# A change to a kernel

A Trainium2 kernel in Tile. Each change is traced through the code before it is run; then its result is given, and at the end why.

## The inputs

From the reference program:

~~~python
D_MODEL = 1024
BATCH = 1
SEQ = 1024
DEPTH = 1
N_MIXERS = 2
D_FF = 4 * D_MODEL
EPS = 1e-6
GLA_HEADS = 4
GLA_DK = D_MODEL // 2
GLA_DV = D_MODEL
GLA_HEAD_K = GLA_DK // GLA_HEADS
GLA_HEAD_V = GLA_DV // GLA_HEADS
GLA_GATE_RANK = 16
GLA_GATE_NORM = 16.0
GLA_CHUNK = 64
GLA_IN = 2 * GLA_DK + 2 * GLA_DV + GLA_GATE_RANK
FOX_HEADS = 16
FOX_HEAD_DIM = D_MODEL // FOX_HEADS
FOX_BLOCK = 128
FOX_IN = 3 * D_MODEL + FOX_HEADS + D_MODEL
kernel_name = "gla_fox_interleaved_hybrid"
_drawn_inputs = setup_inputs
def setup_inputs(seed: int = 0) -> dict:
    key = jax.random.key(seed)
    ks = jax.random.split(key, 24)
    f32 = jnp.float32
    nrm = lambda k, shape, fan_in: jax.random.normal(k, shape, f32) * (fan_in ** -0.5)
    gain = lambda k, n: 1.0 + 0.05 * jax.random.normal(k, (n,), f32)
    return {
        "x": jax.random.normal(ks[0], (BATCH, SEQ, D_MODEL), f32),
        "l0_norm_mix": gain(ks[1], D_MODEL),
        "l0_w_in": nrm(ks[2], (D_MODEL, GLA_IN), D_MODEL),
        "l0_w_gk_up": nrm(ks[3], (GLA_GATE_RANK, GLA_DK), GLA_GATE_RANK),
        "l0_b_gk": 0.1 * jax.random.normal(ks[4], (GLA_DK,), f32),
        "l0_g_onorm": gain(ks[5], GLA_HEAD_V),
        "l0_w_out": nrm(ks[6], (GLA_DV, D_MODEL), GLA_DV),
        "l0_norm_ffn": gain(ks[7], D_MODEL),
        "l0_w_ff1": nrm(ks[8], (D_MODEL, D_FF), D_MODEL),
        "l0_w_ff2": nrm(ks[9], (D_FF, D_MODEL), D_FF),
        "l1_norm_mix": gain(ks[10], D_MODEL),
        "l1_w_in": nrm(ks[11], (D_MODEL, FOX_IN), D_MODEL),
        "l1_b_f": jax.random.uniform(ks[12], (FOX_HEADS,), f32, 1.0, 5.0),
        "l1_g_q": gain(ks[13], FOX_HEAD_DIM),
        "l1_g_k": gain(ks[14], FOX_HEAD_DIM),
        "l1_w_out": nrm(ks[15], (D_MODEL, D_MODEL), D_MODEL),
        "l1_norm_ffn": gain(ks[16], D_MODEL),
        "l1_w_ff1": nrm(ks[17], (D_MODEL, D_FF), D_MODEL),
        "l1_w_ff2": nrm(ks[18], (D_FF, D_MODEL), D_FF),
        "final_norm": gain(ks[19], D_MODEL),
    }
def setup_inputs(seed=0):
    import zlib
    import numpy as np
    out = dict(_drawn_inputs(seed))
    spreads = {}
    factors = {}
    for name, (base, spread) in spreads.items():
        noise = np.random.default_rng([zlib.crc32(name.encode()), seed]).standard_normal(out[name].shape)
        drawn = base * np.exp(spread * noise) if base else spread * noise
        out[name] = __import__('jax').numpy.asarray(drawn.astype(out[name].dtype))
    for name, factor in factors.items():
        out[name] = (out[name] * factor).astype(out[name].dtype)
    return out
~~~

## The kernel

This version passes the check below.

~~~python
from contextlib import ExitStack
import concourse.bass as bass
import concourse.tile as tile
from concourse import mybir
from concourse._compat import with_exitstack
from concourse.masks import make_identity
F32 = mybir.dt.float32
F32R = mybir.dt.float32r
BF16 = mybir.dt.bfloat16
U16 = mybir.dt.uint16
I32 = mybir.dt.int32
AF = mybir.ActivationFunctionType
ALU = mybir.AluOpType
P = 128
T = 1024
D = 1024
KT = D // P
TT = T // P
H = 4
DV = 256
FF = 4096
NF = FF // P
EPS = 1e-6
GN = 1.0 / 16.0
QS = 128.0 ** -0.5
MID = 63
LEVELS = (64, 32, 16, 8, 4, 2, 1)
RANGE = 960.0
def order_after(tc, inst, other, wait=True):
    kind = mybir.DependencyClass.Sync if wait else mybir.DependencyClass.NoSync
    tc.add_manual_dep(inst.ins, other.ins.name, mybir.DependencyInfo(kind, mybir.DependencyReason.DATA),
                      reason="order of phases")
@with_exitstack
def hybrid_trunk(ctx: ExitStack, tc: tile.TileContext, x, xT, w_head, w_r, w_gk, w_up,
                 w_out, w_ff1, w_ff2, vecs, g_fin, out):
    nc = tc.nc
    act, dve, pe, pool = nc.scalar, nc.vector, nc.tensor, nc.gpsimd
    sb = ctx.enter_context(tc.tile_pool(name="sb", bufs=1))
    ps = ctx.enter_context(tc.tile_pool(name="ps", bufs=1, space=bass.MemoryType.PSUM))
    act.preload_act_table_set("natural_log_exp_and_others")
    BUFS = dict(big=4, raw=2, w8=3, v8=2, qk=5, og=8, L=2, t4=3, at=1, t2=1, c4=2,
                S=1, Shl=1, on=2, wup=1, st=8, mm=3, gl=5)
    SHAPE = dict(big=[P, 8, 512], raw=[P, 1024], w8=[P, 2, 1024], v8=[P, 2, 1024], qk=[P, 1024],
                 og=[P, 1024], L=[P, 2, 512], t4=[P, 2, 512], at=[P, 512], t2=[P, 2, 512],
                 c4=[P, 1024], S=[P, DV], Shl=[P, 2, DV], on=[P, DV], wup=[P, 512], st=[P, 8],
                 mm=[P, 512], gl=[P, 512])
    count = [0]
    def new(tag, dtype=F32):
        count[0] += 1
        pool_ = ps if tag in ("mm", "gl") else sb
        return pool_.tile(SHAPE[tag], dtype, tag=tag, bufs=BUFS[tag], name=f"{tag}{count[0]}")
    def f32(ap):
        return ap.bitcast(F32)
    def flat(ap):
        return ap.rearrange("p a b -> p (a b)")
    def mm(o, w, m, start, stop):
        pe.matmul(o, w, m, start=start, stop=stop)
    def mm3(o, whi, wlo, mhi, mlo, start, stop):
        mm(o, whi, mhi, start, False)
        mm(o, whi, mlo, False, False)
        mm(o, wlo, mhi, False, stop)
    def split(hi, lo, src):
        act.activation(hi, src, AF.Copy)
        dve.tensor_tensor(lo, src, f32(hi), op=ALU.subtract)
    vec = sb.tile([P, 30], F32, name="vec")
    nc.scalar.dma_start(vec[:, 0:22], vecs)
    g_mix, b_gk, g_on, g_ffn = vec[:, 0:8], vec[:, 8:12], vec[:, 12:14], vec[:, 14:22]
    one, eps, nb_gk = vec[:, 22:23], vec[:, 23:24], vec[:, 24:28]
    pool.memset(one, 1.0)
    pool.memset(eps, EPS)
    pool.tensor_scalar(nb_gk, b_gk, -1.0, None, op0=ALU.mult)
    ident = sb.tile([P, P], F32, name="ident")
    make_identity(nc, ident)
    ones = sb.tile([P, P], F32, name="ones")
    pool.memset(ones, 1.0)
    cmask = sb.tile([P, 1, P], F32, name="cmask")
    pool.memset(cmask, 1.0)
    pool.affine_select(cmask[:, 0, :], cmask[:, 0, :], [[1, P]], ALU.is_ge, 0.0, base=0, channel_multiplier=-1)
    top = sb.tile([P, 8 * H], F32, name="top")
    def rstd_of(y, ss, n, cnt):
        m, t = new("st")[:, 0:n], new("st")[:, 0:n]
        act.activation(y, ss, AF.Ln, scale=1.0 / cnt, bias=eps)
        act.activation(y, y, AF.Exp, scale=-0.5)
        dve.tensor_scalar(m, ss, -0.5 / cnt, -0.5 * EPS, op0=ALU.mult, op1=ALU.add)
        if n == 1:
            dve.scalar_tensor_tensor(t, y, y, m, op0=ALU.mult, op1=ALU.mult)
        else:
            dve.tensor_tensor(t, y, y, op=ALU.mult)
            dve.tensor_tensor(t, t, m, op=ALU.mult)
        dve.scalar_tensor_tensor(y, t, 1.5, y, op0=ALU.add, op1=ALU.mult)
    def bc(ap, shape):
        return ap.to_broadcast(shape)
    dma = {}
    def unit(src, tag="w8", cuts=1):
        raw = new("raw")
        hl = new(tag, F32R)
        with tc.high_priority():
            n = 1024 // cuts
            for c in range(cuts):
                cs = slice(c * n, (c + 1) * n)
                dma["unit"] = nc.sync.dma_start(raw[:, cs], src[:, cs])
                split(hl[:, 0, cs], hl[:, 1, cs], raw[:, cs])
        return hl
    def run(general):
        stat = {n: sb.tile([P, w], F32, tag=n, bufs=1, name=f"{n}{int(general)}")
                for n, w in dict(ss1=8, rstd1=8, ss2=8, rstd2=8, ss3=16, rstd3=8).items()}
        ss1, rstd1, ss2, rstd2, ss3, rstd3 = (stat[n] for n in ("ss1", "rstd1", "ss2", "rstd2", "ss3", "rstd3"))
        xs = [[new("big", F32R) for hl in range(2)] for hf in range(2)]
        def X(hf, hl, kt):
            return xs[hf][hl][:, kt, :]
        def xtok(t, hl, kt):
            return xs[t // 4][hl][:, kt, (t % 4) * P:(t % 4) * P + P]
        xraw = {}
        def load_x(kt, halves):
            if 0 in halves:
                xraw[kt] = new("og")
            raw = xraw[kt]
            g = g_mix[:, kt:kt + 1]
            for hf in halves:
                r = raw[:, hf * 512:(hf + 1) * 512]
                d = None
                if kt == 0:
                    d = nc.sync.dma_start(r, xT[kt * P:(kt + 1) * P, hf * 512:(hf + 1) * 512])
                elif hf == 0:
                    d = nc.sync.dma_start(raw, xT[kt * P:(kt + 1) * P, :])
                if d is not None and "unit" in dma:
                    order_after(tc, d, dma["unit"], wait=False)
                dve.tensor_scalar(X(hf, 0, kt), r, g, None, op0=ALU.mult)
                dve.scalar_tensor_tensor(X(hf, 1, kt), r, g, f32(X(hf, 0, kt)), op0=ALU.mult, op1=ALU.subtract)
        pq = [new("mm") for _ in range(2)]
        pk = [new("mm"), new("gl")]
        pv = [new("gl") for _ in range(4)]
        rbc = new("c4")
        def qk_part(kt, w, hf):
            for o, c0 in ((pq, 0), (pk, P)):
                mm3(o[hf], w[0][:, c0:c0 + P], w[1][:, c0:c0 + P], X(hf, 0, kt), X(hf, 1, kt), kt == 0, kt == KT - 1)
        def v_part(kt, w, hf):
            for t in range(4 * hf, 4 * hf + 4):
                o = pv[t // 2][:, (t % 2) * DV:(t % 2) * DV + DV]
                mm3(o, xtok(t, 0, kt), xtok(t, 1, kt), w[0][:, 256:512], w[1][:, 256:512],
                    kt == 0 and t % 2 == 0, kt == KT - 1 and t % 2 == 1)
        def token_rms():
            for t in range(TT):
                xr = new("og")
                nc.sync.dma_start(xr, x[t * P:(t + 1) * P, :])
                act.activation(xr, xr, AF.Square, accum_out=ss1[:, t:t + 1])
            rstd_of(rstd1, ss1, 8, D)
        def spread_rms():
            dg = new("t2")
            for hf in range(2):
                pb = new("gl")
                for c in range(4):
                    cs = slice(c * P, c * P + P)
                    dve.tensor_scalar(dg[:, hf, cs], ident, rstd1[:, hf * 4 + c:hf * 4 + c + 1], None, op0=ALU.mult)
                    mm(pb[:, cs], ones, dg[:, hf, cs], True, True)
                act.activation(rbc[:, hf * 512:(hf + 1) * 512], pb, AF.Copy)
        u = None
        for kt in range(KT):
            if kt == 0:
                with tc.high_priority():
                    load_x(0, (0,))
                u = unit(w_head[0, 0], cuts=2)
                with tc.high_priority():
                    load_x(0, (1,))
            else:
                if kt % 2 == 0:
                    u = unit(w_head[0, kt // 2])
                load_x(kt, (0, 1))
            w = [u[:, hl, (kt % 2) * 512:(kt % 2) * 512 + 512] for hl in range(2)]
            if kt == KT - 1:
                token_rms()
                v_part(kt, w, 0)
                v_part(kt, w, 1)
                qk_part(kt, w, 0)
            else:
                qk_part(kt, w, 0)
                v_part(kt, w, 0)
                qk_part(kt, w, 1)
                v_part(kt, w, 1)
        def half(hf):
            return slice(hf * 512, hf * 512 + 512)
        def evac_q(dst, hf, p_, scale):
            if scale is None:
                dve.tensor_tensor(dst[:, half(hf)], p_, rbc[:, half(hf)], op=ALU.mult)
            else:
                dve.scalar_tensor_tensor(dst[:, half(hf)], p_, scale, rbc[:, half(hf)], op0=ALU.mult, op1=ALU.mult)
        def new_v(h, hf):
            if hf == 1 and h in (1, 2):
                return [new("og", F32R), new("og", F32R)]
            t = new("v8", F32R)
            return [t[:, 0, :], t[:, 1, :]]
        def evac_v(v8, t, p_):
            c = t % 4
            dst = [w[:, c * DV:(c + 1) * DV] for w in v8]
            act.activation(dst[0], p_, AF.Copy, scale=rstd1[:, t:t + 1])
            dve.scalar_tensor_tensor(dst[1], p_, rstd1[:, t:t + 1], f32(dst[0]), op0=ALU.mult, op1=ALU.subtract)
        q, k, A, v, og = {}, {}, {}, {}, {}
        for hf in range(2):
            v[0, hf] = new_v(0, hf)
            for t in range(4 * hf, 4 * hf + 4):
                evac_v(v[0, hf], t, pv[t // 2][:, (t % 2) * DV:(t % 2) * DV + DV])
        spread_rms()
        qk_part(KT - 1, w, 1)
        q[0], k[0] = new("qk"), new("qk")
        for hf in range(2):
            evac_q(q[0], hf, pq[hf], QS)
            evac_q(k[0], hf, pk[hf], None)
        wgr = new("og")
        nc.sync.dma_start(wgr[:, 0:128], w_gk)
        wgs = new("og", F32R)
        wgr3 = wgr[:, 0:128].rearrange("p (k r) -> p k r", r=16)
        wgs5 = wgs.rearrange("p (k g b r) -> p k g b r", k=8, g=4, b=2)
        for g in range(4):
            split(wgs5[:, :, g, 0, :], wgs5[:, :, g, 1, :], wgr3)
        wur = new("og")
        for g in range(8):
            nc.sync.dma_start(wur[g * 16:(g + 1) * 16, 0:512], w_up)
        wus = new("wup", F32R)
        act.activation(wus, wur[:, 0:512], AF.Copy)
        for r0 in (32, 96):
            rs = slice(r0, r0 + 32)
            dve.tensor_tensor(wus[rs, :], wur[rs, 0:512], f32(wus[rs, :]), op=ALU.subtract)
        gk = new("c4", F32R)
        for hf in range(2):
            pg = new("gl")
            for kt in range(KT):
                for hl in range(2):
                    mm(pg, wgs[:, kt * P:(kt + 1) * P], X(hf, hl, kt), kt == 0 and hl == 0, kt == KT - 1 and hl == 1)
            tg = new("t2")[:, 0, :]
            dve.tensor_tensor(tg, pg, rbc[:, half(hf)], op=ALU.mult)
            act.activation(gk[:, half(hf)], tg, AF.Copy)
            dve.tensor_tensor(gk[64:128, half(hf)], tg[64:128, :], f32(gk[64:128, half(hf)]), op=ALU.subtract)
        ops = {}
        state = {}
        def gate(h, hf):
            if hf == 0:
                A[h] = new("qk")
            zp = new("gl")
            mm(zp, wus[:, h * P:(h + 1) * P], gk[:, half(hf)], True, True)
            lr = new("t2")
            l, r = lr[:, 0, :], lr[:, 1, :]
            act.activation(l, zp, AF.Abs, bias=b_gk[:, h:h + 1])
            act.activation(l, l, AF.Exp, scale=-1.0)
            act.activation(l, l, AF.Ln, bias=one)
            act.activation(r, zp, AF.Relu, scale=-1.0, bias=nb_gk[:, h:h + 1])
            dve.tensor_tensor(r, r, l, op=ALU.add)
            ah = A[h][:, half(hf)]
            for c in range(4):
                cs = slice(c * P, c * P + P)
                dve.tensor_tensor_scan(ah[:, cs], ones, r[:, cs], 0.0, op0=ALU.mult, op1=ALU.add)
        def chunks(ap):
            return ap.rearrange("p (c t) -> p c t", t=P)
        def prep_fast(h, hf):
            a = chunks(A[h][:, half(hf)])
            L = new("L")
            lq, lk = L[:, 0, :], L[:, 1, :]
            dve.tensor_tensor(chunks(lq), a, bc(a[:, :, MID:MID + 1], [P, 4, P]), op=ALU.subtract)
            act.activation(lk, lq, AF.Exp, scale=GN)
            act.activation(lq, lq, AF.Exp, scale=-GN)
            e = state[h, hf] = new("st")
            e3 = e.rearrange("p (b c) -> p b c", b=2)
            act.activation(e3[:, 0, :].unsqueeze(2), a[:, :, MID:MID + 1], AF.Exp, scale=-GN)
            pool.tensor_copy(e3[:, 1, :].unsqueeze(2), chunks(lq)[:, :, P - 1:P])
            pool.tensor_copy(top[:, 8 * h + 4 * hf:8 * h + 4 * hf + 4].unsqueeze(2), a[:, :, P - 1:P])
            dve.tensor_tensor(lq, lq, q[h][:, half(hf)], op=ALU.mult)
            dve.tensor_tensor(lk, lk, k[h][:, half(hf)], op=ALU.mult)
            ops[h, hf] = lq, lk
        def scores_fast(h, hf):
            lq, lk = ops[h, hf]
            dp = new("gl")
            for c in range(4):
                cs = slice(c * P, c * P + P)
                mm(dp[:, cs], lk[:, cs], lq[:, cs], True, True)
            at = new("at")
            dve.tensor_tensor(chunks(at), chunks(dp), bc(cmask, [P, 4, P]), op=ALU.mult)
            finish_prep(h, hf, at, lq, lk)
        def finish_prep(h, hf, at, lq, lk):
            ah, qb, kd = (new("t4", F32R) for _ in range(3))
            split(ah[:, 0, :], ah[:, 1, :], at)
            split(qb[:, 0, :], qb[:, 1, :], lq)
            kp = new("gl")
            for c in range(4):
                cs = slice(c * P, c * P + P)
                pe.transpose(kp[:, cs], lk[:, cs], ident)
            split(kd[:, 0, :], kd[:, 1, :], kp)
            ops[h, hf] = ah, qb, kd
        def prep_general(h, hf):
            a = A[h][:, half(hf)]
            qh, kh = q[h][:, half(hf)], k[h][:, half(hf)]
            at = new("at")
            pool.memset(at, 0.0)
            dp = new("gl")
            for c in range(4):
                cs = slice(c * P, c * P + P)
                mm(dp[:, cs], kh[:, cs], qh[:, cs], True, True)
            dve.copy_predicated(chunks(at), bc(ident.bitcast(I32).unsqueeze(1), [P, 4, P]), chunks(dp))
            for s in LEVELS:
                nb = 64 // s
                L = new("L")
                lq, lk = L[:, 0, :], L[:, 1, :]
                a3 = a.rearrange("p (n t) -> p n t", t=2 * s)
                d3 = lq.rearrange("p (n t) -> p n t", t=2 * s)
                q3 = qh.rearrange("p (n t) -> p n t", t=2 * s)
                dve.tensor_tensor(d3, a3, bc(a3[:, :, s - 1:s], [P, 4 * nb, 2 * s]), op=ALU.subtract)
                act.activation(d3[:, :, s:], d3[:, :, s:], AF.Exp, scale=-GN)
                act.activation(d3[:, :, :s], d3[:, :, :s], AF.Exp, scale=GN)
                dve.tensor_tensor(lk, lq, kh, op=ALU.mult)
                dve.tensor_tensor(d3[:, :, s:], d3[:, :, s:], q3[:, :, s:], op=ALU.mult)
                lp = new("gl")
                for c in range(4):
                    mm(lp[:, c * 64:(c + 1) * 64], lk[:, c * P:(c + 1) * P], d3[:, c * nb:(c + 1) * nb, s:], True, True)
                a4 = at.rearrange("p (c n t) -> p c n t", c=4, t=2 * s)[:, :, :, s:]
                m4 = bc(level_mask[s].bitcast(U16).rearrange("p o (n t) -> p o n t", t=s), [P, 4, nb, s])
                dve.copy_predicated(a4, m4, lp[:, 0:256].rearrange("p (c n t) -> p c n t", c=4, t=s))
            L = new("L")
            lq, lk = L[:, 0, :], L[:, 1, :]
            act.activation(lq, a, AF.Exp, scale=-GN)
            e = state[h, hf] = new("st")
            e3 = e.rearrange("p (b c) -> p b c", b=2)
            pool.memset(e3[:, 0, :], 1.0)
            pool.tensor_copy(e3[:, 1, :].unsqueeze(2), chunks(lq)[:, :, P - 1:P])
            dve.tensor_tensor(lq, lq, qh, op=ALU.mult)
            dve.tensor_tensor(chunks(lk), chunks(a), bc(chunks(a)[:, :, P - 1:P], [P, 4, P]), op=ALU.subtract)
            act.activation(lk, lk, AF.Exp, scale=GN)
            dve.tensor_tensor(lk, lk, kh, op=ALU.mult)
            finish_prep(h, hf, at, lq, lk)
        def chunk(h, c):
            hf, cc = c // 4, c % 4
            (ah, qb, kd), v8 = ops[h, hf], v[h, hf]
            ks = slice(cc * P, cc * P + P)
            vs = slice(cc * DV, cc * DV + DV)
            o = new("gl")[:, 0:DV]
            S = state.get((h, "S"))
            if c < TT - 1:
                s_ = new("gl")[:, 0:DV]
                mm3(s_, kd[:, 0, ks], kd[:, 1, ks], v8[0][:, vs], v8[1][:, vs], True, True)
                e = state[h, hf].rearrange("p (b c) -> p b c", b=2)
                if general:
                    g_here, g_next = e[:, 1, cc:cc + 1], None
                else:
                    en = state[h, (c + 1) // 4].rearrange("p (b c) -> p b c", b=2)
                    g_here, g_next = state.get((h, "g")), new("st")[:, 0:1]
                    pool.tensor_tensor(g_next, e[:, 1, cc:cc + 1], en[:, 0, (c + 1) % 4:(c + 1) % 4 + 1], op=ALU.mult)
                    state[h, "g"] = g_next
                with tc.high_priority():
                    if c == 0:
                        state[h, "Z"] = new("S")
                        dve.tensor_copy(state[h, "Z"], s_)
                    else:
                        dve.scalar_tensor_tensor(state[h, "Z"], state[h, "Z"], g_here, s_, op0=ALU.mult, op1=ALU.add)
                    Sn = state[h, "S"] = new("Shl", F32R)
                    Z = state[h, "Z"]
                    if general:
                        split(Sn[:, 0, :], Sn[:, 1, :], Z)
                    else:
                        act.activation(Sn[:, 0, :], Z, AF.Copy, scale=g_next)
                        dve.scalar_tensor_tensor(Sn[:, 1, :], Z, g_next, f32(Sn[:, 0, :]),
                                                 op0=ALU.mult, op1=ALU.subtract)
            mm3(o, ah[:, 0, ks], ah[:, 1, ks], v8[0][:, vs], v8[1][:, vs], True, c == 0)
            if c > 0:
                mm3(o, qb[:, 0, ks], qb[:, 1, ks], S[:, 0, :], S[:, 1, :], False, True)
            if c == 0:
                og[2 * h], og[2 * h + 1] = new("og"), new("og")
            ss = new("st")
            on = ops["on", c % 2] = new("on")
            act.activation(on, o, AF.Square, accum_out=ss[:, 0:1])
            rstd_of(ss[:, 1:2], ss[:, 0:1], 1, DV)
            act.activation(on, o, AF.Copy, scale=ss[:, 1:2])
        def chunk_out(h, c):
            on = ops["on", c % 2]
            tp = new("gl")
            for j in range(2):
                pe.transpose(tp[:, j * P:(j + 1) * P], on[:, j * P:(j + 1) * P], ident)
            for j in range(2):
                act.activation(og[2 * h + j][:, c * P:(c + 1) * P], tp[:, j * P:(j + 1) * P], AF.Copy,
                               scale=g_on[:, j:j + 1])
        def proj(box, u, hf, part):
            if part == 0:
                box["p"] = new("mm")
            for kt in range(4 * part, 4 * part + 4):
                ws = slice(kt * P, (kt + 1) * P)
                mm3(box["p"], u[:, 0, ws], u[:, 1, ws], X(hf, 0, kt), X(hf, 1, kt), kt == 0, kt == KT - 1)
            return box["p"]
        def q_steps(h):
            box = {}
            def go(which, hf, part):
                if hf == 0 and part == 0:
                    box["u"] = unit(w_head[h, which])
                    (q, k)[which][h] = new("qk")
                p_ = proj(box, box["u"], hf, part)
                if part == 1:
                    evac_q((q, k)[which][h], hf, p_, (QS, None)[which])
            return [lambda w=w, hf=hf, part=part: go(w, hf, part)
                    for w in range(2) for hf in range(2) for part in range(2)]
        def v_steps(h):
            box = {}
            def go(t):
                if t == 0:
                    box["u"] = [unit(w_head[h, 2]), unit(w_head[h, 3])]
                if t % 4 == 0:
                    v[h, t // 4] = new_v(h, t // 4)
                p_ = new("mm")
                for kt in range(KT):
                    u = box["u"][kt // 4]
                    ws = slice((kt % 4) * DV, (kt % 4 + 1) * DV)
                    mm3(p_[:, 0:DV], xtok(t, 0, kt), xtok(t, 1, kt), u[:, 0, ws], u[:, 1, ws], kt == 0, kt == KT - 1)
                evac_v(v[h, t // 4], t, p_[:, 0:DV])
            return [lambda t=t: go(t) for t in range(TT)]
        def r_steps(h):
            box = {}
            def go(j, hf, part):
                if hf == 0 and part == 0:
                    box[j] = unit(w_r[2 * h + j])
                p_ = proj(box, box[j], hf, part)
                if part == 1:
                    re = new("t2")
                    rr, e = re[:, 0, :], re[:, 1, :]
                    dve.tensor_tensor(rr, p_, rbc[:, half(hf)], op=ALU.mult)
                    act.activation(e, rr, AF.Exp, scale=-1.0)
                    act.activation(e, e, AF.Ln, bias=one)
                    act.activation(e, e, AF.Exp, scale=-1.0)
                    dve.tensor_tensor(rr, rr, e, op=ALU.mult)
                    o = og[2 * h + j][:, half(hf)]
                    return dve.tensor_tensor(o, o, rr, op=ALU.mult)
            return [lambda j=j, hf=hf, part=part: go(j, hf, part)
                    for hf in range(2) for j in range(2) for part in range(2)]
        def all_of(fs):
            return lambda: [f() for f in fs]
        fill = [f for h in range(1, H) for f in q_steps(h) + v_steps(h)] + [f for h in range(3) for f in r_steps(h)]
        if general:
            for h in range(H):
                gate(h, 0)
                gate(h, 1)
                for c in range(TT):
                    if c % 4 == 0:
                        prep_general(h, c // 4)
                    chunk(h, c)
                    chunk_out(h, c)
                for f in fill[16 * h:16 * h + 16] if h < 3 else fill[48:]:
                    f()
        else:
            def g(f, *args):
                return lambda: f(*args)
            def both_preps(h):
                prep_fast(h, 0)
                prep_fast(h, 1)
            def head_steps(h):
                last = h == H - 1
                return [
                    [g(chunk, h, 0)] + ([g(chunk_out, h - 1, 7)] if h else []),
                    [g(chunk, h, 1), g(chunk_out, h, 0)],
                    [g(chunk, h, 2), g(chunk_out, h, 1)],
                    [g(chunk, h, 3), g(chunk_out, h, 2)],
                    [g(scores_fast, h, 1), g(chunk_out, h, 3)],
                    [] if last else [g(gate, h + 1, 0), g(gate, h + 1, 1)],
                    [g(chunk, h, 4)],
                    [g(chunk, h, 5), g(chunk_out, h, 4)] + ([] if last else [g(both_preps, h + 1)]),
                    [g(chunk, h, 6), g(chunk_out, h, 5)],
                    [g(chunk, h, 7), g(chunk_out, h, 6)],
                    [g(chunk_out, h, 7)] if last else [g(scores_fast, h + 1, 0)],
                    [],
                ]
            for f in fill[:2]:
                f()
            gate(0, 0)
            gate(0, 1)
            both_preps(0)
            for f in fill[2:5]:
                f()
            scores_fast(0, 0)
            for f in fill[5:6]:
                f()
            rest = fill[6:]
            todo = [st for h in range(H) for st in head_steps(h)]
            done = 0
            for n, st in enumerate(todo):
                for f in st:
                    f()
                upto = len(rest) * (n + 1) // len(todo)
                for f in rest[done:upto]:
                    f()
                done = upto
        last = [f() for f in r_steps(3)][3]
        if not general:
            over = new("st")
            dve.tensor_reduce(over[:, 0:1], top, axis=mybir.AxisListType.X, op=ALU.max)
            dve.tensor_scalar(over[:, 1:2], over[:, 0:1], RANGE, None, op0=ALU.is_gt)
            pf = new("gl")
            mm(pf[:, 0:1], ones, over[:, 1:2], True, True)
            dve.tensor_copy(flag, pf[:, 0:1])
        ogs = [[new("big", F32R) for hl in range(2)] for hf in range(2)]
        for hf in range(2):
            for i in range(8):
                split(ogs[hf][0][:, i, :], ogs[hf][1][:, i, :], og[i][:, half(hf)])
        x1 = {}
        wtags = ["w8", "w8", "w8", "v8", "v8"]
        wn = [0]
        def unit2(src):
            wn[0] += 1
            return unit(src, wtags[(wn[0] - 1) % 5])
        def out_proj(hf, dh, units, tiles):
            for c in tiles:
                t = hf * 4 + c
                if t not in x1:
                    x1[t] = new("qk") if t < 5 else flat(new("L" if t < 7 else "t4"))
                    order_after(tc, nc.sync.dma_start(x1[t], x[t * P:(t + 1) * P, :]), last)
                p_ = new("mm")
                ks = slice(c * P, c * P + P)
                for kt in range(KT):
                    u = units[kt // 2]
                    ws = slice((kt % 2) * 512, (kt % 2) * 512 + 512)
                    mm3(p_, ogs[hf][0][:, kt, ks], ogs[hf][1][:, kt, ks], u[:, 0, ws], u[:, 1, ws],
                        kt == 0, kt == KT - 1)
                xd = x1[t][:, half(dh)]
                dve.tensor_tensor(xd, p_, xd, op=ALU.add)
        x1t = {}
        def X1(hf, hl, kt):
            if hf == 0:
                return x1t[0, hl, kt // 2][:, half(kt % 2)]
            return x1t[1, hl][:, kt, :]
        def normed(hf):
            xn = []
            for c in range(4):
                t = hf * 4 + c
                xt = flat(new("t4")) if c < 2 else new("c4")
                act.activation(xt, x1[t], AF.Square, accum_out=ss2[:, t:t + 1])
                rstd_of(rstd2[:, t:t + 1], ss2[:, t:t + 1], 1, D)
                dve.tensor_scalar(xt, x1[t], rstd2[:, t:t + 1], None, op0=ALU.mult)
                xn.append(xt)
            return xn
        def transposed(hf, xn, kts):
            for kt in kts:
                if hf == 0 and kt % 2 == 0:
                    x1t[0, 0, kt // 2], x1t[0, 1, kt // 2] = new("og", F32R), new("og", F32R)
                elif hf == 1 and kt == 0:
                    x1t[1, 0], x1t[1, 1] = new("big", F32R), new("big", F32R)
                p_ = new("gl")
                for c in range(4):
                    pe.transpose(p_[:, c * P:(c + 1) * P], xn[c][:, kt * P:(kt + 1) * P], ident)
                hi, lo = X1(hf, 0, kt), X1(hf, 1, kt)
                act.activation(hi, p_, AF.Copy, scale=g_ffn[:, kt:kt + 1])
                dve.scalar_tensor_tensor(lo, p_, g_ffn[:, kt:kt + 1], f32(hi), op0=ALU.mult, op1=ALU.subtract)
        def wo(dh):
            return [unit2(w_out[dh * 4 + i]) for i in range(4)]
        w0 = wo(0)
        out_proj(0, 0, w0, range(4))
        w1 = wo(1)
        out_proj(0, 1, w1, range(4))
        xn = normed(0)
        out_proj(1, 1, w1, (0, 1))
        transposed(0, xn, range(0, 4))
        out_proj(1, 1, w1, (2,))
        transposed(0, xn, range(4, 8))
        out_proj(1, 1, w1, (3,))
        w0 = wo(0)
        out_proj(1, 0, w0, range(4))
        xn = normed(1)
        gfin = None
        NB = NF // 2
        for b in range(NB):
            u1 = [unit2(w_ff1[2 * b + f]) for f in range(2)]
            a = new("big", F32R).rearrange("p (f l h) t -> p f l h t", f=2, l=2)
            for hf in range(2):
                if b == 0 and hf == 1:
                    transposed(1, xn, range(KT))
                rs = new("t2" if hf == 0 else "t4")
                for f in range(2):
                    p_ = new("mm" if f else "gl")
                    for kt in range(KT):
                        ws = slice(kt * P, (kt + 1) * P)
                        mm3(p_, u1[f][:, 0, ws], u1[f][:, 1, ws], X1(hf, 0, kt), X1(hf, 1, kt), kt == 0, kt == KT - 1)
                    r = rs[:, f, :]
                    act.activation(r, p_, AF.Relu)
                    dve.tensor_tensor(r, r, r, op=ALU.mult)
                    split(a[:, f, 0, hf, :], a[:, f, 1, hf, :], r)
            u2 = [unit2(w_ff2[2 * b + f]) for f in range(2)]
            if b == NB - 1:
                gfin = new("c4")
                nc.sync.dma_start(gfin, g_fin)
            for t in range(TT):
                ks = slice((t % 4) * P, (t % 4) * P + P)
                y = new("og") if b == NB - 1 else None
                for dh in range(2):
                    p_ = new("mm" if dh else "gl")
                    for f in range(2):
                        mm3(p_, a[:, f, 0, t // 4, ks], a[:, f, 1, t // 4, ks],
                            u2[f][:, 0, half(dh)], u2[f][:, 1, half(dh)], f == 0, f == 1)
                    xd = x1[t][:, half(dh)]
                    dve.tensor_tensor(xd, p_, xd, op=ALU.add)
                    if b == NB - 1:
                        act.activation(y[:, half(dh)], xd, AF.Square, accum_out=ss3[:, 2 * t + dh:2 * t + dh + 1])
                if b == NB - 1:
                    ss = ss3[:, 2 * t:2 * t + 1]
                    dve.tensor_tensor(ss, ss, ss3[:, 2 * t + 1:2 * t + 2], op=ALU.add)
                    rstd_of(rstd3[:, t:t + 1], ss, 1, D)
                    for dh in range(2):
                        dve.scalar_tensor_tensor(y[:, half(dh)], x1[t][:, half(dh)], rstd3[:, t:t + 1],
                                                 gfin[:, half(dh)], op0=ALU.mult, op1=ALU.mult)
                        nc.sync.dma_start(out[t * P:(t + 1) * P, half(dh)], y[:, half(dh)])
    flag = sb.tile([P, 1], I32, name="flag")
    with tc.manual_schedule(engines={mybir.EngineType.PE}):
        run(False)
    go_general = nc.values_load(flag[0:1, 0:1], min_val=0, max_val=P)
    with tc.If(go_general > 0):
        level_mask = {}
        masks = new("on").bitcast(BF16)
        pool.memset(masks, 1.0)
        for n, s in enumerate(LEVELS):
            nb = 64 // s
            m = masks[:, n * 64:(n + 1) * 64].unsqueeze(1)
            mv = m.rearrange("p o (b t) -> p (o b) t", t=s)
            pool.affine_select(mv, mv, [[-2 * s, nb], [0, s]], ALU.is_ge, 0.0, base=0, channel_multiplier=1)
            pool.affine_select(mv, mv, [[2 * s, nb], [0, s]], ALU.is_ge, 0.0, base=s - 1, channel_multiplier=-1)
            level_mask[s] = m
        run(True)
def lay_out(inputs):
    import numpy as np
    def f(name):
        return np.asarray(inputs[name])
    x = f("x").reshape(T, D)
    w_in = f("l0_w_in")
    wq, wk, wv, wr, wg = (w_in[:, a:b] for a, b in ((0, 512), (512, 1024), (1024, 2048), (2048, 3072), (3072, 3088)))
    def stat(w):
        return w.reshape(KT, P, -1).transpose(1, 0, 2)
    w_head = np.empty((H, 4, P, 1024), np.float32)
    h0 = np.concatenate([wq[:, :P], wk[:, :P], wv[:, :DV]], axis=1)
    w_head[0] = h0.reshape(4, 2, P, 512).transpose(0, 2, 1, 3).reshape(4, P, 1024)
    for h in range(1, H):
        w_head[h, 0] = stat(wq[:, h * P:(h + 1) * P]).reshape(P, 1024)
        w_head[h, 1] = stat(wk[:, h * P:(h + 1) * P]).reshape(P, 1024)
        w_head[h, 2:] = wv[:, h * DV:(h + 1) * DV].reshape(2, 4, P, DV).transpose(0, 2, 1, 3).reshape(2, P, 1024)
    w_r = wr.reshape(KT, P, 8, P).transpose(2, 1, 0, 3).reshape(8, P, 1024)
    w_out = f("l0_w_out").reshape(4, 2, P, 2, 512).transpose(3, 0, 2, 1, 4).reshape(8, P, 1024)
    w_ff1 = f("l0_w_ff1").reshape(KT, P, NF, P).transpose(2, 1, 0, 3).reshape(NF, P, 1024)
    w_ff2 = f("l0_w_ff2").reshape(NF, P, 1024)
    vecs = np.concatenate([f("l0_norm_mix").reshape(8, P).T, f("l0_b_gk").reshape(4, P).T,
                           f("l0_g_onorm").reshape(2, P).T, f("l0_norm_ffn").reshape(8, P).T], axis=1)
    arrays = dict(
        x=x, xT=x.T, w_head=w_head, w_r=w_r, w_gk=stat(wg).reshape(P, 128), w_up=f("l0_w_gk_up"),
        w_out=w_out, w_ff1=w_ff1, w_ff2=w_ff2, vecs=vecs,
        g_fin=np.broadcast_to(f("final_norm").reshape(1, D), (P, D)),
    )
    return {n: np.ascontiguousarray(a) for n, a in arrays.items()}
def kernel(**inputs):
    import concourse.bacc as bacc
    from concourse.bass_utils import run_bass_kernel_spmd
    arrays = lay_out(inputs)
    nc = bacc.Bacc("TRN2", target_bir_lowering=False, num_devices=1)
    args = {n: nc.dram_tensor(f"in_{n}", a.shape, mybir.dt.from_np(a.dtype), kind="ExternalInput").ap()
            for n, a in arrays.items()}
    args["out"] = nc.dram_tensor("out_y", (T, D), F32, kind="ExternalOutput").ap()
    with tile.TileContext(nc) as tc:
        hybrid_trunk(tc, **args)
    r = run_bass_kernel_spmd(nc, [{f"in_{n}": a for n, a in arrays.items()}], core_ids=[0])
    return r.results[0]["out_y"].reshape(1, T, D)
~~~

## The check

Each version is built for the chip and then run in the instruction-level simulator with its race detector on. The run must end, and the outputs must be finite and agree with the reference within bounds. A version can fail by a data race, a semaphore race, a deadlock, NaN or inf, wrong values, a read of memory that it has not written, or a refusal by the build. The simulator fills memory that was never written with NaN and refuses most reads of bytes that still belong to an earlier tile. Tile gives a tile its slot at its first write; tiles of one tag take their slots in the order in which the code first writes them, while other ready work may be reordered; a deadlock over slots is found when the kernel is built.

## Change 1, to the kernel above

~~~diff
--- before.py
+++ after.py
@@ -363,9 +363,10 @@
                 og[2 * h], og[2 * h + 1] = new("og"), new("og")
             ss = new("st")
             on = ops["on", c % 2] = new("on")
-            act.activation(on, o, AF.Square, accum_out=ss[:, 0:1])
-            rstd_of(ss[:, 1:2], ss[:, 0:1], 1, DV)
-            act.activation(on, o, AF.Copy, scale=ss[:, 1:2])
+            with tc.high_priority():
+                act.activation(on, o, AF.Square, accum_out=ss[:, 0:1])
+                rstd_of(ss[:, 1:2], ss[:, 0:1], 1, DV)
+                act.activation(on, o, AF.Copy, scale=ss[:, 1:2])
         def chunk_out(h, c):
             on = ops["on", c % 2]
             tp = new("gl")
@@ -460,17 +461,17 @@
                     [g(chunk_out, h, 7)] if last else [g(scores_fast, h + 1, 0)],
                     [],
                 ]
-            for f in fill[:2]:
+            for f in fill[:1]:
                 f()
             gate(0, 0)
             gate(0, 1)
             both_preps(0)
-            for f in fill[2:5]:
+            for f in fill[1:6]:
                 f()
             scores_fast(0, 0)
-            for f in fill[5:6]:
+            for f in fill[6:8]:
                 f()
-            rest = fill[6:]
+            rest = fill[8:]
             todo = [st for h in range(H) for st in head_steps(h)]
             done = 0
             for n, st in enumerate(todo):
~~~

### Trace

1. Diff, in order.
   - Hunk 1, `chunk`: the Square activation, `rstd_of(...)` and the scaled Copy move under `tc.high_priority()`. It touches tags `on` (2), `st` (8) and `o` in `gl` (5). Operands are unchanged.
   - Hunk 2a: `fill[:2]` becomes `fill[:1]` before `gate(0, 0)`. It touches `mm` (3), `qk` (5), `w8` (3) and `raw` (2).
   - Hunk 2b: `fill[2:5]` becomes `fill[1:6]` before `scores_fast(0, 0)`.
   - Hunk 2c: `fill[5:6]` becomes `fill[6:8]`, and `rest = fill[6:]` becomes `rest = fill[8:]`. This moves every later fill step against the chunks. It touches `mm`, `v8` (2), `og`, `w8` and `qk`.

2. Hunk 1: does the raised priority let a read pass its producer? The Square reads `o`, which `mm3(o, ...)` writes. `rstd_of` reads `ss[:, 0:1]`, and the Copy reads `o` and `ss[:, 1:2]`. These are tracked tile accesses, and priority only chooses among ready work. The second write of `on` overwrites the Square's scratch result, which is a tracked write after write on one engine. Inside `rstd_of`, `m` and `t` take two `st` slots in code order, so the order of first writes in the code is unchanged. The data flow closes here.

3. Hunk 2a: `q_steps(1)` yields, in order, (w0,hf0,p0), (w0,hf0,p1), (w0,hf1,p0), (w0,hf1,p1), then the same four for w1. `fill[0]` allocates `box["u"]`, `q[1]` and `box["p"]`, and runs kt 0..3 with start at kt 0. `gate(0, 0)` and `gate(0, 1)` now come before `fill[1]` finishes kt 4..7.
   Can the gate's `mm(zp, ..., True, True)` clear the open group's written-bits? `zp` is a `gl` tile and `box["p"]` is an `mm` tile. Each is [P,512] fp32, which is 2 KiB, one whole bank. The Trainium skill's PSUM page limits the start flag's clear to the output's own bank. The open group survives. One `mm` slot stays held across the gates, and the gates use no `mm`.

4. `qk` order of first writes: `q[0]`, `k[0]`, and then `q[1]`, `A[0]` and `k[1]` fill the five slots. `q[1]` is now first written by the evac in `fill[1]`, which comes after `A[0]`. That is harmless, because five slots hold all five tiles whatever their order. `fill[4]` sets `k[1]`. Nothing here needs a sixth slot before `A[1]`, at the `gate(h + 1, 0)` step, by which time both preps of head 0 have read `q[0]`. Closed.

5. Hunk 2b: `fill[1:6]` is the rest of q and the first half of k. Each ends in `evac_q`, which reads `rbc` and writes `q[1]` or `k[1]`. Both have slots, so the `mm` tiles drain. `scores_fast(0, 0)` needs `ops[0, 0]` from `both_preps(0)`, already issued. `fill[6:8]` completes `k[1]`. Closed.

6. Hunk 2c. `fill` has 3*16 + 3*8 = 72 entries, so `rest` has 64 entries (66 before). `todo` has 4*12 = 48 steps, and `upto = len(rest) * (n + 1) // 48`.
   - n=0: 64//48 = 1, so after `chunk(0,0)` comes `fill[8]`.
   - n=1: 128//48 = 2, so after `chunk(0,1)` comes `fill[9]`.
   - n=2: 192//48 = 4, so after `chunk(0,2)` come `fill[10]` and `fill[11]`.
   - n=3: `chunk(0,3)` first, then (256//48 = 5) `fill[12]`.
   - n=47: 64, so the list is exhausted and no step is lost.

   `fill[8]` to `fill[15]` are `v_steps(1)`, t = 0..7. Four of them, t = 0..3, therefore now precede `chunk(0,3)`.

7. What do these four steps need? Each does `p_ = new("mm")`, 24 matmuls, then `evac_v(v[h, t // 4], t, ...)`. At t=0, `v[1, 0] = new_v(1, 0)`. The `og` branch requires `hf == 1`, so this is `new("v8", F32R)`.
   `v8` has two slots. `new_v(0, 0)` and `new_v(0, 1)` both took `v8`, since `h in (1, 2)` is false for head 0. `v[1, 0]` is the third `v8` tile and gets a slot at its first write, `act.activation(dst[0], p_, AF.Copy, ...)`.

8. When does a `v8` slot come free? `chunk` reads `v[h, hf]` with `hf = c // 4`. So `v[0, 0]` is read by chunks 0, 1, 2 and 3 in `mm3(s_, ...)` and `mm3(o, ...)`. `v[0, 1]` is read by chunks 4..7. The earliest release follows the matmuls of `chunk(0,3)`.

9. Can the tensor engine reach `chunk(0,3)`? The three `mm` slots are free after `fill[7]`, because `evac_q` drains them.
   - t=0 takes slot 1; its evac waits for a `v8` slot.
   - t=1 takes slot 2; its evac writes the same `v[1, 0]` and waits.
   - t=2 takes slot 3; its evac waits for the same reason.
   - t=3 needs a fourth `mm` slot. The earliest to come free is t=0's, after both reads in `evac_v` at t=0.

   Those reads belong to the instructions that write `v[1, 0]`, so they wait for `chunk(0,3)`, which lies behind t=3 in code order.

10. Could the tensor engine take `chunk(0,3)` before t=3? The run is under `tc.manual_schedule(engines={mybir.EngineType.PE})`, which puts that engine in the order written. High priority on ACT and DVE work does not move a matmul. The ACT and DVE reordering cannot help either, since every `evac_v` of t=0..3 needs the one missing slot.

11. Test against the count before the change: `rest = fill[6:]` with 66 entries gives 1, 2, 4 after n = 0, 1, 2, which is `fill[6]` to `fill[9]`. Only t=0 and t=1 precede `chunk(0,3)`, holding two of the three `mm` slots. `chunk(0,3)` then issues, frees `v[0, 0]`, and the evacs drain. The two-step shift raises two pending tiles to four, against three slots.

12. Remaining place, `w8`: `fill[8]` allocates two units while q's and k's units are already finished. Three slots hold them, so the loads do not block earlier.

13. Weighing: the priority hunk and the split of the q group are sound. The new offset of `rest` closes a cycle: the t=3 matmul waits for an `mm` slot, that slot for `evac_v` at t=0, that evac for a `v8` slot, that slot for `chunk(0,3)`, and `chunk(0,3)` for the t=3 matmul ahead of it on the tensor queue. It holds on every schedule with the written PE order. The forecast is a deadlock over slots, found at build.

Verdict before the run: it deadlocks (chance of passing: 4 in 100).

### Result

The version deadlocked.

~~~text
DeadlockException: Deadlock detected!
Tile w8188_1389 (needed by I-1391, InstActivation from kernel.py::63) is waiting for a slot of tag 'w8' of pool 'sb' (bufs=3); all of that tag's slots are held by w8155_1222, w893_815, w895_820.
Tile v896_824 (needed by I-850, InstActivation from kernel.py::195) is waiting for a slot of tag 'v8' of pool 'sb' (bufs=2); all of that tag's slots are held by v840_486, v841_495.
Tile raw212_1505 (needed by I-1507, InstDMACopy from kernel.py::101) is waiting for a slot of tag 'raw' of pool 'sb' (bufs=2); all of that tag's slots are held by raw187_1388, raw210_1500.
Tile mm118_972 (needed by I-973, InstMatmult from kernel.py::57) is waiting for a slot of tag 'mm' of pool 'ps' (bufs=3); all of that tag's slots are held by mm107_885, mm117_945, mm97_825.
If the tiles on a line above must be live at the same time, raise bufs= for their tag or give some of them another tag.
  line 653, in kernel: with tile.TileContext(nc) as tc:
~~~

## Trying a fix

Steps 7 to 11 found this fault. Tag `v8` is held by `v840` and `v841`, head 0's two tiles, while `v896` is `v[1, 0]`; `mm118` is t=3's fourth `mm` tile. A repair must let at most three of these steps precede `chunk(0,3)`; adjusting `upto` keeps the new prefixes.

~~~diff
--- before.py
+++ after.py
@@ -478,5 +478,5 @@
                 for f in st:
                     f()
-                upto = len(rest) * (n + 1) // len(todo)
+                upto = len(rest) * n // (len(todo) - 1)
                 for f in rest[done:upto]:
                     f()
~~~

The counts after n = 0, 1, 2 become 0, 1, 2, so only t=0 and t=1 precede `chunk(0,3)`; at n=47 all 64 steps are issued. The risk is later order: `v[3, 1]` starts at n=28, after `chunk(2,3)` at n=27; `q[2]` and `k[2]` end before n=19, `q[3]` and `k[3]` before n=31, each ahead of its prep. `og` peaks at eight slots. A hidden fault in the raised priority remains possible but unlikely. Chance of passing: 88 in 100.

The patched version passed the check.

The patched version passed: the built schedule no longer deadlocks. That is a cure, not proven for either hunk alone, and it was not run on a chip. It keeps both prefixes and the raised priority, but gives up the value step between `chunk(0,0)` and `chunk(0,1)`. "A repair must let at most three" is too strong: another tag with a free slot for `v[1, 0]` could also break the cycle.

## Why change 1 failed

A tile gets its slot at its first write, and an engine kept in written order cannot pass an instruction that waits for a slot. The first rule is Tile's; the second comes from `manual_schedule` on PE. Before the change, two of the first four `rest` entries were q steps, whose evacuation needs no `v8` slot, so an `mm` slot stayed free until `chunk(0,3)`.

On a chip. The build stops while the instructions are being ordered, so no program exists and nothing reaches a chip.

The trace in hindsight. Steps 6 to 11 decided it, and their counts recompute. Step 10 rested on reading `tc.manual_schedule(engines={mybir.EngineType.PE})` as the written order, whose definition is not printed; the deadlock agrees with it. Step 12's tag `w8` also appears in the message, but by the numbers that `new` counts, `w893_815` and `w895_820` are the two value units that `fill[8]` allocates, held by the stalled value steps, not an earlier block. Step 1 is too wide where it says that every later fill step moves against the chunks: `fill[68]`, for one, is issued at n=45 before and after the change, which does not touch the verdict. The priority hunk and the early split of the q group stand unchanged in the patched version.

To carry over. When fill work is shifted against steps that free a slot, count the accumulator slots that the producers placed before the releasing step hold while waiting, and compare that with the slots their tag has, given an engine kept in written order.
